# HGRN2 mixer block: the queue that stores each head's output, and the slots of the output-gate steps in the per-head schedule

A Trainium2 kernel in raw Bass, reviewed for correctness before it was run.

## The reference

~~~python
import jax, jax.numpy as jnp
from jax import lax
import numpy as np
D_MODEL = 1024
BATCH = 1
SEQ = 1024
DEPTH = 2
DEC_BATCH = 8
DEC_SEQ = 1
PAST_LEN = 4096
PAGE_SIZE = 128
N_META = 16
N_A_LAYERS = DEPTH // 2
N_B_LAYERS = DEPTH - N_A_LAYERS
HG_HEADS = 8
HG_KDIM = 128
HG_VDIM = D_MODEL // HG_HEADS
HG_FDIM = HG_HEADS * HG_KDIM
HG_CHUNK = 64
LB_FLOOR = 1e-30
MLA_HEADS = 8
KV_LORA = 256
Q_LORA = 384
NOPE_DIM = 128
ROPE_DIM = 64
V_DIM = 128
ROPE_THETA = 10000.0
ATTN_SCALE = (NOPE_DIM + ROPE_DIM) ** -0.5
Q_BLOCK = 128
MASK_VALUE = -1e30
D_FF = 4 * D_MODEL
EPS = 1e-6
kernel_name = "yoco_hgrn2_mla_decoder_step"
def rmsnorm(x, g):
    xf = x.astype(jnp.float32)
    y = xf * lax.rsqrt(jnp.mean(xf * xf, axis=-1, keepdims=True) + EPS)
    return (y * g.astype(jnp.float32)).astype(x.dtype)
def sq_relu_mlp(x, w_up, w_down):
    h = jax.nn.relu(x @ w_up)
    return (h * h) @ w_down
def rope(x, pos):
    half = ROPE_DIM // 2
    inv_freq = ROPE_THETA ** (-jnp.arange(half, dtype=jnp.float32) / half)
    ang = pos.astype(jnp.float32)[:, None] * inv_freq[None, :]
    shape = (ang.shape[0],) + (1,) * (x.ndim - 3) + (half,)
    cos = jnp.cos(ang).reshape(shape)
    sin = jnp.sin(ang).reshape(shape)
    xf = x.astype(jnp.float32)
    x1, x2 = xf[..., :half], xf[..., half:]
    return jnp.concatenate([x1 * cos - x2 * sin, x2 * cos + x1 * sin], axis=-1).astype(x.dtype)
def hgrn2_chunk(S0, q, logf, k, v):
    L = q.shape[1]
    b = jnp.cumsum(logf, axis=1)
    causal = jnp.tril(jnp.ones((L, L), dtype=bool))[None, :, :, None, None]
    diff = b[:, :, None] - b[:, None, :]
    decay = jnp.where(causal, jnp.exp(jnp.where(causal, diff, 0.0)), 0.0)
    scores = jnp.einsum('bthk,btshk,bshk->bhts', q, decay, k)
    out = (jnp.einsum('bthk,bhkv->bthv', q * jnp.exp(b), S0)
           + jnp.einsum('bhts,bshv->bthv', scores, v))
    b_last = b[:, -1]
    S = (jnp.exp(b_last)[..., None] * S0
         + jnp.einsum('bshk,bshv->bhkv', k * jnp.exp(b_last[:, None] - b), v))
    return S, out
def hgrn2_recurrence(S0, q, logf, k, v, n_lead):
    Bsz, L = q.shape[0], q.shape[1]
    S, out_lead = hgrn2_chunk(S0, q[:, :n_lead], logf[:, :n_lead], k[:, :n_lead], v[:, :n_lead])
    rest = L - n_lead
    if rest == 0:
        return S, out_lead
    n_chunks = rest // HG_CHUNK
    def to_chunks(t):
        t = t[:, n_lead:]
        return jnp.moveaxis(t.reshape((Bsz, n_chunks, HG_CHUNK) + t.shape[2:]), 1, 0)
    S, out_rest = lax.scan(lambda s, c: hgrn2_chunk(s, c[0], c[1], c[2], c[3]), S,
                           (to_chunks(q), to_chunks(logf), to_chunks(k), to_chunks(v)))
    out_rest = jnp.moveaxis(out_rest, 0, 1).reshape(Bsz, rest, HG_HEADS, HG_VDIM)
    return S, jnp.concatenate([out_lead, out_rest], axis=1)
def hgrn2_mixer(xn, S0, w_q, w_f, w_i, w_g, g_norm, w_o, lb, n_lead):
    Bsz, L, _ = xn.shape
    f32 = jnp.float32
    hk = (Bsz, L, HG_HEADS, HG_KDIM)
    hv = (Bsz, L, HG_HEADS, HG_VDIM)
    q = jax.nn.silu((xn @ w_q).astype(f32)).reshape(hk)
    z = (xn @ w_f).astype(f32).reshape(hk)
    lbh = lb.reshape(HG_HEADS, HG_KDIM)
    logf = jnp.logaddexp(jnp.log1p(-lbh) + jax.nn.log_sigmoid(z),
                         jnp.log(jnp.maximum(lbh, LB_FLOOR)))
    k = (1.0 - lbh) * jax.nn.sigmoid(-z)
    v = (xn @ w_i).astype(f32).reshape(hv)
    S, o = hgrn2_recurrence(S0.astype(f32), q, logf, k, v, n_lead)
    o = rmsnorm(o, g_norm.reshape(HG_HEADS, HG_VDIM))
    o = o * jax.nn.silu((xn @ w_g).astype(f32)).reshape(hv)
    return o.reshape(Bsz, L, D_MODEL).astype(xn.dtype) @ w_o, S.astype(S0.dtype)
def shared_kv(h, pos, norm_kv, w_dkv, kv_norm, w_kr):
    hn = rmsnorm(h, norm_kv)
    ckv = rmsnorm(hn @ w_dkv, kv_norm)
    krope = rope(hn @ w_kr, pos)
    return ckv, krope
def mla_queries(xn, pos, w_dq, q_norm, w_uq, w_uk):
    cq = rmsnorm(xn @ w_dq, q_norm)
    q = jnp.einsum('bsr,rhd->bshd', cq, w_uq)
    q_nope = q[..., :NOPE_DIM]
    q_rope = rope(q[..., NOPE_DIM:], pos)
    q_lat = jnp.einsum('bshn,rhn->bshr', q_nope, w_uk)
    return q_lat, q_rope
def mla_output(o_lat, w_uv, w_o):
    Bsz, L = o_lat.shape[0], o_lat.shape[1]
    o = jnp.einsum('bshr,rhv->bshv', o_lat, w_uv)
    return o.reshape(Bsz, L, MLA_HEADS * V_DIM) @ w_o
def mla_scores(q_lat, q_rope, ckv, krope):
    s = jnp.einsum('bqhr,bkr->bhqk', q_lat, ckv) + jnp.einsum('bqhp,bkp->bhqk', q_rope, krope)
    return s.astype(jnp.float32) * ATTN_SCALE
def attend_dense(q_lat, q_rope, q_pos, ckv, krope, k_pos):
    s = mla_scores(q_lat, q_rope, ckv, krope)
    s = jnp.where((k_pos[None, :] <= q_pos[:, None])[None, None], s, MASK_VALUE)
    p = jax.nn.softmax(s, axis=-1).astype(ckv.dtype)
    return jnp.einsum('bhqk,bkr->bqhr', p, ckv)
def trunk(h, pos, hg_state0, n_lead, attend, p):
    lbs = jax.nn.softmax(p["hg_lower_bounds"].astype(jnp.float32), axis=0)
    lbs = jnp.cumsum(lbs, axis=0) - lbs[0]
    new_states = []
    ckv = krope = None
    for layer in range(DEPTH):
        xn = rmsnorm(h, p["norm_mix"][layer])
        if layer < N_A_LAYERS:
            mix, s_new = hgrn2_mixer(xn, hg_state0[layer], p["hg_wq"][layer], p["hg_wf"][layer],
                                     p["hg_wi"][layer], p["hg_wg"][layer], p["hg_gnorm"][layer],
                                     p["hg_wo"][layer], lbs[layer], n_lead)
            new_states.append(s_new)
        else:
            j = layer - N_A_LAYERS
            q_lat, q_rope = mla_queries(xn, pos, p["w_dq"][j], p["q_norm"][j], p["w_uq"][j], p["w_uk"])
            mix = mla_output(attend(q_lat, q_rope, pos, ckv, krope), p["w_uv"], p["w_o"][j])
        h = h + mix.astype(h.dtype)
        h = h + sq_relu_mlp(rmsnorm(h, p["norm_mlp"][layer]), p["w_up"][layer], p["w_down"][layer])
        if layer == N_A_LAYERS - 1:
            ckv, krope = shared_kv(h, pos, p["norm_kv"], p["w_dkv"], p["kv_norm"], p["w_kr"])
    return rmsnorm(h, p["norm_final"]), jnp.stack(new_states), ckv, krope
def setup_inputs(seed: int = 0) -> dict:
    key = jax.random.key(seed)
    ks = iter(jax.random.split(key, 40))
    f32 = jnp.float32
    def w(shape, fan_in):
        return jax.random.normal(next(ks), shape, f32) * (fan_in ** -0.5)
    def gain(shape):
        return 1.0 + 0.02 * jax.random.normal(next(ks), shape, f32)
    n_pages = PAST_LEN // PAGE_SIZE
    n_phys = (DEC_BATCH * n_pages * 5) // 4
    x_prompt = jax.random.normal(next(ks), (BATCH, SEQ, D_MODEL), f32)
    x_sample = jax.random.normal(next(ks), (DEC_BATCH, DEC_SEQ, D_MODEL), f32)
    state_hgrn = 0.5 * jax.random.normal(next(ks), (N_A_LAYERS, DEC_BATCH, HG_HEADS, HG_KDIM, HG_VDIM), f32)
    cache_ckv = jax.random.normal(next(ks), (n_phys, PAGE_SIZE, KV_LORA), f32)
    cache_krope = jax.random.normal(next(ks), (n_phys, PAGE_SIZE, ROPE_DIM), f32)
    page_table = jax.random.permutation(next(ks), n_phys)[: DEC_BATCH * n_pages].reshape(
        DEC_BATCH, n_pages).astype(jnp.int32)
    return {
        "x_prompt": x_prompt,
        "x_sample": x_sample,
        "state_hgrn": state_hgrn,
        "cache_ckv": cache_ckv,
        "cache_krope": cache_krope,
        "page_table": page_table,
        "meta_tokens": jax.random.normal(next(ks), (N_META, D_MODEL), f32),
        "norm_mix": gain((DEPTH, D_MODEL)),
        "norm_mlp": gain((DEPTH, D_MODEL)),
        "norm_final": gain((D_MODEL,)),
        "hg_wq": w((N_A_LAYERS, D_MODEL, HG_FDIM), D_MODEL),
        "hg_wf": w((N_A_LAYERS, D_MODEL, HG_FDIM), D_MODEL),
        "hg_wi": w((N_A_LAYERS, D_MODEL, D_MODEL), D_MODEL),
        "hg_wg": w((N_A_LAYERS, D_MODEL, D_MODEL), D_MODEL),
        "hg_gnorm": gain((N_A_LAYERS, D_MODEL)),
        "hg_wo": w((N_A_LAYERS, D_MODEL, D_MODEL), D_MODEL),
        "hg_lower_bounds": jax.random.normal(next(ks), (N_A_LAYERS, HG_FDIM), f32),
        "norm_kv": gain((D_MODEL,)),
        "w_dkv": w((D_MODEL, KV_LORA), D_MODEL),
        "kv_norm": gain((KV_LORA,)),
        "w_kr": w((D_MODEL, ROPE_DIM), D_MODEL),
        "w_uk": w((KV_LORA, MLA_HEADS, NOPE_DIM), KV_LORA),
        "w_uv": w((KV_LORA, MLA_HEADS, V_DIM), KV_LORA),
        "w_dq": w((N_B_LAYERS, D_MODEL, Q_LORA), D_MODEL),
        "q_norm": gain((N_B_LAYERS, Q_LORA)),
        "w_uq": w((N_B_LAYERS, Q_LORA, MLA_HEADS, NOPE_DIM + ROPE_DIM), Q_LORA),
        "w_o": w((N_B_LAYERS, MLA_HEADS * V_DIM, D_MODEL), MLA_HEADS * V_DIM),
        "w_up": w((DEPTH, D_MODEL, D_FF), D_MODEL),
        "w_down": w((DEPTH, D_FF, D_MODEL), D_FF),
    }
def reference(x_prompt, x_sample, state_hgrn, cache_ckv, cache_krope, page_table,
              meta_tokens, norm_mix, norm_mlp, norm_final,
              hg_wq, hg_wf, hg_wi, hg_wg, hg_gnorm, hg_wo, hg_lower_bounds,
              norm_kv, w_dkv, kv_norm, w_kr, w_uk, w_uv,
              w_dq, q_norm, w_uq, w_o, w_up, w_down):
    p = dict(norm_mix=norm_mix, norm_mlp=norm_mlp, norm_final=norm_final,
             hg_wq=hg_wq, hg_wf=hg_wf, hg_wi=hg_wi, hg_wg=hg_wg, hg_gnorm=hg_gnorm, hg_wo=hg_wo,
             hg_lower_bounds=hg_lower_bounds, norm_kv=norm_kv, w_dkv=w_dkv, kv_norm=kv_norm,
             w_kr=w_kr, w_uk=w_uk, w_uv=w_uv, w_dq=w_dq, q_norm=q_norm, w_uq=w_uq, w_o=w_o,
             w_up=w_up, w_down=w_down)
    b_p, seq = x_prompt.shape[0], x_prompt.shape[1]
    meta = jnp.broadcast_to(meta_tokens.astype(x_prompt.dtype)[None], (b_p, N_META, D_MODEL))
    h_p = jnp.concatenate([meta, x_prompt], axis=1)
    pos_p = jnp.arange(N_META + seq, dtype=jnp.int32)
    s0_p = jnp.zeros((N_A_LAYERS, b_p, HG_HEADS, HG_KDIM, HG_VDIM), jnp.float32)
    n_blk = seq // Q_BLOCK
    def prompt_attend(q_lat, q_rope, pos, ckv, krope):
        o_meta = attend_dense(q_lat[:, :N_META], q_rope[:, :N_META], pos[:N_META],
                              ckv[:, :N_META], krope[:, :N_META], pos[:N_META])
        def blocks(t):
            t = t[:, N_META:]
            return jnp.moveaxis(t.reshape((b_p, n_blk, Q_BLOCK) + t.shape[2:]), 1, 0)
        o = lax.map(lambda a: attend_dense(a[0], a[1], a[2], ckv, krope, pos),
                    (blocks(q_lat), blocks(q_rope), pos[N_META:].reshape(n_blk, Q_BLOCK)))
        o = jnp.moveaxis(o, 0, 1).reshape(b_p, seq, MLA_HEADS, KV_LORA)
        return jnp.concatenate([o_meta, o], axis=1)
    out_p, state_hgrn_prompt, ckv_prompt, krope_prompt = trunk(h_p, pos_p, s0_p, N_META, prompt_attend, p)
    y_prompt = out_p[:, N_META:]
    b_s, dec = x_sample.shape[0], x_sample.shape[1]
    pos_s = PAST_LEN + jnp.arange(dec, dtype=jnp.int32)
    ckv_past = cache_ckv[page_table].reshape(b_s, -1, KV_LORA)
    krope_past = cache_krope[page_table].reshape(b_s, -1, ROPE_DIM)
    n_past = ckv_past.shape[1]
    def sample_attend(q_lat, q_rope, pos, ckv_new, krope_new):
        s_past = mla_scores(q_lat, q_rope, ckv_past, krope_past)
        s_new = mla_scores(q_lat, q_rope, ckv_new, krope_new)
        s_new = jnp.where((pos[None, :] <= pos[:, None])[None, None], s_new, MASK_VALUE)
        pr = jax.nn.softmax(jnp.concatenate([s_past, s_new], axis=-1), axis=-1).astype(ckv_new.dtype)
        return (jnp.einsum('bhqk,bkr->bqhr', pr[..., :n_past], ckv_past)
                + jnp.einsum('bhqk,bkr->bqhr', pr[..., n_past:], ckv_new))
    y_sample, state_hgrn_sample, ckv_sample, krope_sample = trunk(x_sample, pos_s, state_hgrn, dec,
                                                                  sample_attend, p)
    return (y_prompt, y_sample, state_hgrn_prompt, ckv_prompt, krope_prompt,
            state_hgrn_sample, ckv_sample, krope_sample)
_drawn_inputs = setup_inputs
def setup_inputs(seed=0):
    import zlib
    import numpy as np
    out = dict(_drawn_inputs(seed))
    spreads = {}
    factors = {'cache_ckv': 3.327,
     'cache_krope': 6.405,
     'norm_final': 2.854,
     'hg_gnorm': 4.97,
     'norm_kv': 2.803,
     'kv_norm': 2.908,
     'q_norm': 8.0}
    for name, (base, spread) in spreads.items():
        noise = np.random.default_rng([zlib.crc32(name.encode()), seed]).standard_normal(out[name].shape)
        drawn = base * np.exp(spread * noise) if base else spread * noise
        out[name] = __import__('jax').numpy.asarray(drawn.astype(out[name].dtype))
    for name, factor in factors.items():
        out[name] = (out[name] * factor).astype(out[name].dtype)
    return out
~~~

## The kernel before

This version passed the check below.

Parts that the change does not touch are left out, as marked.

~~~python
from contextlib import ExitStack
import numpy as np
import concourse.bass as bass
from concourse import mybir
F32 = mybir.dt.float32
F32R = mybir.dt.float32r
I32 = mybir.dt.int32
ALU = mybir.AluOpType
ACT = mybir.ActivationFunctionType
AX = mybir.AxisListType
P = 128
D = 1024
KD = D // P
SEQ, N_META, DEC = 1024, 16, 8
PROMPT = N_META + SEQ
NTOK = PROMPT + DEC
NB = 3
TC = 350
T = NB * TC
NT = -(-NTOK // P)
FULL = PROMPT // P
TAIL = PROMPT - FULL * P
LAST = NTOK - FULL * P
HEADS = 8
KV, QL, NOPE, ROPE = 256, 384, 128, 64
KC, KQ = KV // P, QL // P
D_FF = 4 * D
PAGE, PAST = 128, 4096
PAGES = PAST // PAGE
EPS = 1e-6
LB_FLOOR = 1e-30
ATTN_SCALE = (NOPE + ROPE) ** -0.5
MASKED = -1e30
WB = 1024
LEVELS = [1, 2, 4, 8, 16, 32, 64]
# ... lines 36 to 52 left out
def setup(nc, ctx, dram):
    k = Core()
    k.nc, k.dram = nc, dram
    def sb(name, shape, dt=F32):
        return ctx.enter_context(nc.sbuf_tensor(name, shape, dt))
    def sem(name):
        return ctx.enter_context(nc.semaphore(name))
# ... lines 60 to 72 left out
    k.G = ctx.enter_context(nc.psum_tensor("G", [P, 2, NB, 512], F32))
    k.M = ctx.enter_context(nc.psum_tensor("M", [P, 2, 512], F32))
# ... lines 75 to 102 left out
def alloc_x(k, mem, name):
    k.xg_hi = mem.enter_context(k.nc.sbuf_tensor(f"xg_hi{name}", [P, KD, T], F32R))
    k.xg_lo = mem.enter_context(k.nc.sbuf_tensor(f"xg_lo{name}", [P, KD, T], F32R))
# ... lines 106 to 108 left out
def split_blocks(k, pool, count, widths=(WB, WB)):
    nc, n0, per = k.nc, k.n_w, len(widths)
    assert n0 % 2 == 0 and per % 2 == 0 and count % per == 0
    with pool.Fori(0, count // per) as i:
        for j, width in enumerate(widths):
            slot, n = j % 2, i * per + n0 + j
# ... lines 115 to 124 left out
def rows_of(w, nk, c0, n, r0=0):
    return w[bass.ds(r0, nk * P), bass.ds(c0, n)].rearrange("(t p) n -> p t n", p=P)
ORDER = (("hi", "lo"), ("lo", "hi"), ("hi", "hi"))
def products(nc, outs, w, x, tiles, nk):
# ... lines 129 to 176 left out
def load_tokens(k):
    nc, dr = k.nc, k.dram
    xp = dr["x_prompt"][0]
    head = P - N_META
    with ExitStack() as mem:
        x_in = mem.enter_context(nc.sbuf_tensor("x_in", [P, NT, D], F32))
# ... lines 183 to 188 left out
        with nc.Block() as block:
            @block.sync
            def _(sp):
                sp.dma_start(x_in[0:N_META, 0, :], dr["meta_tokens"]).then_inc(first, 16)
                sp.dma_start(x_in[N_META:P, 0, :], xp[0:head, :]).then_inc(first, 16)
                sp.dma_start(x_in[:, 1:FULL, :], xp[head:head + (FULL - 1) * P, :].rearrange(
                    "(t p) d -> p t d", p=P)).then_inc(middle, 16)
                sp.dma_start(x_in[0:TAIL, FULL, :], xp[SEQ - TAIL:SEQ, :]).then_inc(last, 16)
# ... lines 197 to 239 left out
M_HEAD = 38
SLOTS = 16
# ... lines 242 to 248 left out
def hgrn(k):
# ... lines 250 to 254 left out
    wq, wf, wi, wg = (dr[n][0] for n in ("hg_wq", "hg_wf", "hg_wi", "hg_wg"))
    o_scratch = dr["o_scratch"]
    with ExitStack() as mem:
        def sb(name, shape, dt=F32):
            return mem.enter_context(nc.sbuf_tensor(name, shape, dt))
        qf = sb("qf", [P, 2, T])
        q_new, f_new = qf[:, 0, :], qf[:, 1, :]
        k_new, v_new, z_new, sig = (sb(n, [P, T]) for n in ("k_new", "v_new", "z_new", "sig"))
        Q, K, o_head = (sb(n, [P, T]) for n in ("Q", "K", "o_head"))
        gates = sb("gates", [P, n_gates])
        v_tok, k_tok = (sb(n, [P, NT, P]) for n in ("v_tok", "k_tok"))
        A = sb("A", [P, NT, P])
        S = sb("S", [P, NT + 1, P])
        s_old, s_new = (sb(n, [P, DEC, P]) for n in ("s_old", "s_new"))
        k_one = sb("k_one", [P, DEC, P])
        f_dec = sb("f_dec", [P, DEC])
        level_mask = sb("level_mask", [P, len(LEVELS), P], I32)
        lb = sb("lb", [P, KD, 5])
        g_head = sb("g_head", [P, KD])
        total, root, sq = K, Q, qf
        def sem(n):
            return k.sem("h_" + n)
        consts = sem("consts")
        lin = sem("lin")
        sigd = sem("sig")
        staged = sem("staged")
        level = sem("level")
        v_there, k_there = sem("v_tok"), sem("k_tok")
        k_one_there = sem("k_one")
        states = sem("states")
        o_there = sem("o_head")
        rooted = sem("rooted")
        o_ready = sem("o_ready")
        o_stored, s_stored, s_loaded = sem("o_stored"), sem("s_stored"), sem("s_loaded")
        zeroed = sem("zeroed")
        def use(h, u):
            return u % 2, h * M_HEAD + m0 + u
        def freed(h, u):
            return h * (M_HEAD // 2) + m_read[u % 2] + u // 2
        def chunk(c, n=P):
            return slice(c * P, c * P + n)
        with nc.Block() as block:
            @block.sync
            def _(sp):
                def head(i):
                    for slot, w in enumerate((wq, wf, wi, wg)):
                        load_block(k, sp, i * 4 + w0 + slot, slot % 2, KD, P, rows_of(w, KD, i * P, P))
                with sp.Fori(0, HEADS) as i:
                    head(i)
            @block.gpsimd
            def _(pool):
                split_blocks(k, pool, 4 * HEADS)
            @block.tensor
            def _(pe):
                x = act_parts(k.xg_hi, k.xg_lo)
                def gemm(i, slot):
                    j, part = slot // 4, slot % 4
                    n, g = i * 4 + w0 + j, i * 4 + g0 + 1 + j
                    if part == 0:
                        pe.wait_ge(k.w_split, n + 3)
                        pe.wait_ge(k.g_free, g - 1)
                    ins = products(nc, banks(k, (g0 + 1 + j) % 2), w_parts(k, j % 2, P), x,
                                   (2 * part, 2 * part + 1), KD)
                    if part == 3:
                        ins.then_inc(k.g_done, 1)
                        pe.wait_ge(k.g_done, g + 1)
                        pe.sem_inc(k.w_used, 1)
                def small(h, u, makers):
                    b, n = use(h, u)
                    wait_apart(k, pe, k.m_free[b], freed(h, u))
                    for make in makers:
                        ins = make(k.M[:, b, :])
                    ins.then_inc(k.m_done, 1)
                def turns(h, u, src):
                    for a in range(3):
                        tiles = range(4 * a, min(4 * a + 4, NT))
                        small(h, u + a, [lambda m, c=c: pe.transpose(
                            m[0:P if c < FULL else LAST, (c % 4) * P:(c % 4 + 1) * P],
                            src[:, chunk(c, P if c < FULL else LAST)], k.ident[:, :]) for c in tiles])
                def scores(h, u, lhs, rhs, tail):
                    for a in range(2):
                        small(h, u + a, [lambda m, c=c: nc.tensor.matmul(
                            m[:, (c % 4) * P:(c % 4 + 1) * P], lhs[:, chunk(c)], rhs[:, chunk(c)],
                            start=True, stop=True) for c in range(4 * a, 4 * a + 4)])
                    if tail:
                        small(h, u + 2, [lambda m: nc.tensor.matmul(
                            m[0:TAIL, 0:TAIL], lhs[:, chunk(FULL, TAIL)], rhs[:, chunk(FULL, TAIL)],
                            start=True, stop=True)])
                def outputs(m, c, n):
# ... lines 344 to 348 left out
                def rec(h, slot):
                    if slot == 0:
                        pe.wait_ge(staged, h + 1)
                        turns(h, 0, v_new)
                        scores(h, 3, k_new, q_new, True)
                    elif slot <= len(LEVELS):
                        li = slot - 1
                        pe.wait_ge(level, h * 8 + li + 1)
                        u = 6 + 3 * li if li < 4 else 18 + 2 * (li - 4)
                        scores(h, u, K, Q, li < 4)
                    elif slot == 8:
                        pe.wait_ge(level, h * 8 + 8)
                        turns(h, 24, K)
                    elif slot == 9:
                        pe.wait_ge(v_there, h + 1)
                        pe.wait_ge(k_there, h + 1)
# ... lines 365 to 368 left out
                        small(h, 29, [lambda m: nc.tensor.matmul(
                            m[:, 0:P], k_tok[0:TAIL, FULL, :], v_tok[0:TAIL, FULL, :],
                            start=True, stop=True)])
                    elif slot == 10:
                        pe.wait_ge(k_one_there, h + 1)
                        for a in range(2):
                            small(h, 30 + a, [lambda m, b=b: nc.tensor.matmul(
                                m[:, (b % 4) * P:(b % 4 + 1) * P], k_one[0:LAST, b, :],
                                v_tok[0:LAST, FULL, :], start=True, stop=True)
                                for b in range(4 * a, 4 * a + 4)])
                    elif slot == 12:
                        pe.wait_ge(states, h + 1)
                        for a in range(2):
                            small(h, 32 + a, [lambda m, c=c: outputs(m, c, P)
                                              for c in range(4 * a, 4 * a + 4)])
                        small(h, 34, [lambda m: outputs(m, FULL, TAIL)] + [
# ... lines 385 to 387 left out
                            for b in range(DEC)])
                    elif slot == 13:
                        pe.wait_ge(o_there, h + 1)
                        for c in range(NB):
# ... lines 392 to 400 left out
                for slot in range(4, SLOTS):
                    gemm(0, slot)
                with pe.Fori(0, HEADS - 1) as h:
                    both(h)
                for slot in range(SLOTS):
                    rec(HEADS - 1, slot)
            @block.scalar
            def _(act):
# ... lines 409 to 414 left out
                def load_states(h):
                    act.dma_start(s_old[:, :, :], dr["state_hgrn"][0, :, bass.ds(h, 1)].rearrange(
                        "b o k v -> k (b o) v")).then_inc(s_loaded, 16)
                def evac(i, j):
                    if j == 0:
                        act.wait_ge(lin, i * 3 + 1)
                        nc.scalar.activation(sig[:, :], q_new, ACT.Sigmoid).then_inc(sigd, 1)
                    elif j == 1:
                        act.wait_ge(lin, i * 3 + 2)
                        nc.scalar.activation(k_new[:, :], f_new, ACT.Sigmoid, scale=-1.0)
                        nc.scalar.activation(f_new, f_new, ACT.Sigmoid).then_inc(sigd, 1)
                    elif j == 3:
                        act.wait_ge(lin, i * 3 + 3)
                        nc.scalar.activation(sig[:, :], z_new[:, :], ACT.Sigmoid).then_inc(sigd, 1)
# ... lines 429 to 435 left out
                                                 ACT.Copy).then_inc(k.m_free[b], 1)
                        else:
                            nc.scalar.activation(dst[0:LAST, FULL, :], k.M[0:LAST, b, 0:P],
                                                 ACT.Copy).then_inc(k.m_free[b], 1)
                    act.wait_ge(k.m_free[b], freed(h, u + 2) + 1)
                    act.sem_inc(there, 1)
                def rec(h, slot):
                    if slot == 0:
                        from_turns(h, 0, v_tok, v_there)
                    elif slot == 8:
                        from_turns(h, 24, k_tok, k_there)
                    elif slot == 12:
                        act.wait_ge(states, h + 1)
                        act.dma_start(dr["state_hgrn_prompt"][0, 0, bass.ds(h, 1)].rearrange(
                            "o k v -> (o k) v"), S[:, NT, :]).then_inc(s_stored, 16)
                        act.dma_start(dr["state_hgrn_sample"][0, :, bass.ds(h, 1)].rearrange(
                            "b o k v -> k (b o) v"), s_new[:, :, :]).then_inc(s_stored, 16)
                        if not isinstance(h, int):
                            load_states(h + 1)
                        act.wait_ge(o_stored, h * 16)
                        for a in range(3):
                            b, n = use(h, 32 + a)
                            act.wait_ge(k.m_done, n + 1)
                            w = 4 * P if a < 2 else LAST
                            nc.scalar.activation(o_head[:, 4 * P * a:4 * P * a + w], k.M[:, b, 0:w],
                                                 ACT.Copy).then_inc(k.m_free[b], 1)
                        for b in range(2):
                            act.wait_ge(k.m_free[b], freed(h, 34) + (1 if b == 0 else 0))
                        nc.scalar.activation(Q[:, :], o_head[:, :], ACT.Square).then_inc(o_there, 1)
                    elif slot == 13:
                        for c in range(NB):
                            b, n = use(h, 35 + c)
                            act.wait_ge(k.m_done, n + 1)
                            ins = nc.scalar.activation(K[:, c * TC:(c + 1) * TC], k.M[:, b, 0:TC], ACT.Sqrt,
                                                       bias=k.eps[:, 0:1], scale=1.0 / P)
                            ins.then_inc(k.m_free[b], 1)
                        act.wait_ge(k.m_free[1], freed(h, 37) + 1)
                        act.wait_ge(k.m_free[0], freed(h, 36) + 1)
                        act.sem_inc(rooted, 1)
                    elif slot == 14:
                        act.wait_ge(o_ready, h + 1)
                        act.dma_start(o_scratch[bass.ds(h, 1)].rearrange("o p t -> (o p) t"),
                                      o_head[:, :]).then_inc(o_stored, 16)
                def both(h):
                    for slot in range(SLOTS):
                        rec(h, slot)
                        if slot == 0:
                            evac(h, 3)
                        elif slot in (4, 8) and not isinstance(h, int):
                            evac(h + 1, slot // 4 - 1)
                load_states(0)
                for j in range(2):
                    evac(0, j)
                with act.Fori(0, HEADS - 1) as h:
                    both(h)
                both(HEADS - 1)
                act.wait_ge(o_stored, 16 * HEADS)
                act.wait_ge(s_stored, 32 * HEADS)
            @block.vector
            def _(dve):
                link = Chain(dve, k.dve_chain, k.n_dve)
                nc.vector.memset(o_head[:, NTOK:T], 0.0).then_inc(zeroed, 1)
                nc.vector.memset(A[:, :, :], 0.0).then_inc(zeroed, 1)
                dve.wait_ge(zeroed, 2)
                norm_dve(k, dve, lambda t: k.h[:, t, :], lambda t: k.g_mix[:, 0, t:t + 1], KD, sq,
                         k.xg_hi, k.xg_lo, total[:, :], root[:, :], k.rstd[:, :], g0, sq0, x0, nn0)
                dve.wait_ge(consts, 48)
                raw, e, share, rest, floor = (lb[:, :, j] for j in range(5))
                link(nc.vector.tensor_tensor(e, raw, raw, ALU.subtract))
                link(nc.vector.tensor_scalar(e, e, 1.0, None, ALU.add))
                link(nc.vector.reciprocal(share, e))
                link(nc.vector.tensor_tensor(share, share, e, ALU.mult))
                link(nc.vector.tensor_tensor(e, share, share, ALU.subtract))
                link(nc.vector.tensor_scalar(rest, e, -1.0, 1.0, ALU.mult, ALU.add))
                link(nc.vector.tensor_scalar(floor, e, LB_FLOOR, None, ALU.max))
                def take(i, j):
                    g = i * 4 + g0 + 1 + j
                    dst = (q_new, f_new, v_new[:, :], z_new[:, :])[j]
                    dve.wait_ge(k.g_done, g + 1)
                    ins = nc.vector.tensor_tensor(in3(dst), tile(k, (g0 + 1 + j) % 2), in3(k.rstd[:, :]),
                                                  ALU.mult)
                    ins.then_inc(k.g_free, 1)
                    dve.wait_ge(k.g_free, g + 1)
                    dve.sem_inc(staged if j == 2 else lin, 1)
                def gate(i, j):
                    dve.wait_ge(sigd, i * 3 + (0, 1, None, 2)[j] + 1)
                    if j == 0:
                        link(nc.vector.tensor_tensor(q_new, q_new, sig[:, :], ALU.mult))
                    elif j == 1:
                        link(nc.vector.tensor_scalar(f_new, f_new, lb[:, bass.ds(i, 1), 3],
                                                     lb[:, bass.ds(i, 1), 4], ALU.mult, ALU.add))
                        link(nc.vector.tensor_scalar(k_new[:, :], k_new[:, :], lb[:, bass.ds(i, 1), 3], None,
                                                     ALU.mult))
                    else:
# ... lines 530 to 558 left out
                def rec(h, slot):
                    if slot == 0:
# ... lines 561 to 566 left out
                        select(h, 3, -1, True)
                    elif slot <= len(LEVELS):
                        li = slot - 1
                        m = LEVELS[li]
# ... lines 571 to 584 left out
                        dve.sem_inc(level, 1)
                    elif slot == 8:
                        dve.wait_ge(k_there, h + 1)
                        nc.vector.tensor_tensor(
                            k_one[0:LAST, :, :], k_tok[0:LAST, FULL:FULL + 1, :].broadcast_to([LAST, DEC, P]),
                            k.ident[0:LAST, TAIL:LAST].unsqueeze(2).broadcast_to([LAST, DEC, P]),
                            ALU.mult).then_inc(k_one_there, 1)
                    elif slot == 9:
                        whole, tail_gates = blocks_of(P), blocks_of(TAIL)
                        dve.wait_ge(s_stored, h * 32)
                        for c in range(NT):
                            b, n = use(h, 27 + c // 4)
                            dve.wait_ge(k.m_done, n + 1)
                            m = k.M[:, b, (c % 4) * P:(c % 4 + 1) * P]
                            gate = whole[:, c:c + 1] if c < FULL else tail_gates[:, FULL * P // TAIL:FULL * P // TAIL + 1]
                            if c == 0:
                                ins = nc.vector.tensor_copy(S[:, 1, :], m)
                            else:
                                ins = nc.vector.scalar_tensor_tensor(out=S[:, c + 1, :], in0=S[:, c, :], scalar=gate,
                                                                     in1=m, op0=ALU.mult, op1=ALU.add)
                            if c % 4 == 3 or c == FULL:
                                link(ins)
                                dve.sem_inc(k.m_free[b], 1)
                            else:
                                link(ins)
                    elif slot == 10:
                        dve.wait_ge(s_loaded, h * 16 + 16)
                        for c in range(DEC):
                            b, n = use(h, 30 + c // 4)
                            dve.wait_ge(k.m_done, n + 1)
                            ins = nc.vector.scalar_tensor_tensor(
                                out=s_new[:, c, :], in0=s_old[:, c, :], scalar=f_dec[:, c:c + 1],
                                in1=k.M[:, b, (c % 4) * P:(c % 4 + 1) * P], op0=ALU.mult, op1=ALU.add)
                            if c % 4 == 3:
                                ins.then_inc(k.m_free[b], 1)
                        dve.wait_ge(k.m_free[1], freed(h, 31) + 1)
                        dve.sem_inc(states, 1)
                    elif slot == 13:
                        dve.wait_ge(rooted, h + 1)
                        link(nc.vector.reciprocal(K[:, :], K[:, :]))
                        link(nc.vector.scalar_tensor_tensor(out=o_head[:, :], in0=o_head[:, :],
                                                            scalar=g_head[:, bass.ds(h, 1)], in1=K[:, :],
                                                            op0=ALU.mult, op1=ALU.mult))
                        link(nc.vector.tensor_tensor(o_head[:, :], o_head[:, :], z_new[:, :], ALU.mult))
                        dve.sem_inc(o_ready, 1)
                def both(h):
                    new = not isinstance(h, int)
                    for slot in range(SLOTS):
                        rec(h, slot)
                        if slot == 0:
                            take(h, 3)
                        elif slot == 1:
                            gate(h, 3)
                        elif new and slot % 4 == 0:
                            take(h + 1, slot // 4 - 1)
                        elif new and slot in (5, 9):
                            gate(h + 1, slot // 4 - 1)
                for j in range(3):
                    take(0, j)
                    if j < 2:
                        gate(0, j)
                with dve.Fori(0, HEADS - 1) as h:
                    link.enter(h, 0, REC_LINKS + 4)
                    both(h)
                link.leave(HEADS - 1)
                both(HEADS - 1)
                k.n_dve = link.base + link.n
    k.n_w += 4 * HEADS
    k.n_g += 4 * HEADS + 1
    k.n_m += M_HEAD * HEADS
    k.m_read = [n + M_HEAD // 2 * HEADS for n in m_read]
    k.n_sq += KD
    k.n_x += KD
    k.n_norm += 1
REC_LINKS = 27
def project_stored(k, scratch, w):
    nc = k.nc
    w0, g0, x0, loads = k.n_w, k.n_g, k.n_x, k.n_loads
    with ExitStack() as mem:
        o_in = mem.enter_context(nc.sbuf_tensor(f"o_in{w0}", [P, KD, T], F32))
        with nc.Block() as block:
            @block.sync
            def _(sp):
                with sp.Fori(0, KD // 2) as i:
                    for slot in range(2):
                        load_block(k, sp, i * 2 + w0 + slot, slot, KD, P, rows_of(w, KD, (i * 2 + slot) * P, P))
            @block.gpsimd
            def _(pool):
                split_blocks(k, pool, KD)
            @block.scalar
            def _(act):
# ... lines 676 to 683 left out
            def _(pe):
                x = act_parts(k.xg_hi, k.xg_lo)
                first_product(k, pe, w0, g0, 0, g0 % 2, x, x0, KD, P)
                block_product(k, pe, w0 + 1, g0 + 1, 1, (g0 + 1) % 2, x, KD, P)
                with pe.Fori(1, KD // 2) as i:
                    for slot in range(2):
                        block_product(k, pe, i * 2 + w0 + slot, i * 2 + g0 + slot, slot, (g0 + slot) % 2,
                                      x, KD, P)
            @block.vector
            def _(dve):
                for t in range(KD):
                    dve.wait_ge(k.hi_ready, x0 + t + 1)
                    nc.vector.tensor_tensor(k.xg_lo[:, t, :], o_in[:, t, :], k.xg_hi[:, t, :],
                                            ALU.subtract).then_inc(k.x_ready, 1)
                with dve.Fori(0, KD // 2) as i:
                    for slot in range(2):
                        add_tile(k, dve, i * 2 + g0 + slot, (g0 + slot) % 2, i * 2 + slot)
# ... lines 701 to 723 left out
def add_tile(k, dve, g, g_slot, t):
    dve.wait_ge(k.g_done, g + 1)
    h = k.h[:, bass.ds(t, 1), :].rearrange("p o (c n) -> p (o c) n", c=NB)
    k.nc.vector.tensor_tensor(h, h, tile(k, g_slot), ALU.add).then_inc(k.g_free, 1)
GROUP = 4
GROUPS = D_FF // (GROUP * P)
def mlp(k, layer):
# ... lines 731 to 734 left out
    with ExitStack() as mem:
        def sb(name, shape, dt=F32):
            return mem.enter_context(nc.sbuf_tensor(f"{name}_{layer}", shape, dt))
# ... lines 738 to 747 left out
        with nc.Block() as block:
            @block.sync
            def _(sp):
# ... lines 751 to 757 left out
                load_up(0, w0)
                with sp.Fori(0, GROUPS - 1) as g:
                    load_up(g + 1, w_at(g, "up_next"))
                    load_down(g, w_at(g, "down"))
# ... lines 762 to 766 left out
            def _(act):
# ... lines 768 to 773 left out
                group(0, 0)
                with act.Fori(0, GROUPS // 2 - 1) as i:
                    group(i * 2 + 1, 1)
                    group(i * 2 + 2, 0)
                group(GROUPS - 1, 1)
            @block.tensor
            def _(pe):
# ... lines 781 to 792 left out
                products_up(w0, g0 + 1, 1)
                with pe.Fori(0, GROUPS // 2 - 1) as i:
                    for half in range(2):
                        g = i * 2 + half
# ... lines 797 to 803 left out
            def _(dve):
# ... lines 805 to 823 left out
                take_up(0, 0, g0 + 1)
                with dve.Fori(0, GROUPS // 2 - 1) as i:
                    for half in range(2):
                        g = i * 2 + half
# ... lines 828 to 841 left out
def alloc_keys(k, mem):
    keys = Keys()
    def sb(name, shape, dt=F32):
        return mem.enter_context(k.nc.sbuf_tensor(name, shape, dt))
# ... lines 846 to 861 left out
def latents(k, keys):
# ... lines 863 to 865 left out
    G_NORM, G_C, G_R, G_TURN, G_CN = 0, 1, 3, 4, 5
    cos, sin, rot = keys.cos, keys.sin, keys.rot
    with ExitStack() as mem:
        def sb(name, shape, dt=F32):
            return mem.enter_context(nc.sbuf_tensor(name, shape, dt))
# ... lines 871 to 1009 left out
def query_latent(k):
    nc, dr = k.nc, k.dram
    w0, g0, sq0, x0, nn0 = k.n_w, k.n_g, k.n_sq, k.n_x, k.n_norm
    with ExitStack() as mem:
        def sb(name, shape, dt=F32):
            return mem.enter_context(nc.sbuf_tensor(name, shape, dt))
# ... lines 1016 to 1067 left out
G_ATT = 5 + NT
M_ATT = 14
ATT_LINKS = 31
# ... lines 1071 to 1074 left out
def prompt_attention(k, keys, scratch):
# ... lines 1076 to 1090 left out
    with ExitStack() as mem:
        def sb(name, shape, dt=F32):
            return mem.enter_context(nc.sbuf_tensor(name, shape, dt))
# ... lines 1094 to 1097 left out
        causal = sb("causal", [P, P])
        o_head = sb("a_o_head", [P, T])
        top, bottom, total, share = (sb(n, [P, NT]) for n in ("top", "bottom", "row_sum", "share"))
        def sem(n):
# ... lines 1102 to 1112 left out
        o_there = sem("o_there")
        o_stored = sem("o_stored")
        def g_of(h, j):
            return h * G_ATT + g0 + j, (g0 + j) % 2
# ... lines 1117 to 1122 left out
        with nc.Block() as block:
            @block.sync
            def _(sp):
                with sp.Fori(0, HEADS) as h:
                    n = h * 4 + w0
                    uq = w_uq[:, bass.ds(h, 1), :].rearrange("(t p) o n -> p t (o n)", p=P)
                    load_block(k, sp, n, 0, KQ, NOPE, uq[:, :, 0:NOPE])
                    load_block(k, sp, n + 1, 1, KQ, ROPE, uq[:, :, NOPE:NOPE + ROPE])
                    for j, w in enumerate((w_uk, w_uv)):
                        load_block(k, sp, n + 2 + j, j, KC, P,
                                   w[:, bass.ds(h, 1), :].rearrange("(t p) o n -> p t (o n)", p=P))
            @block.gpsimd
            def _(pool):
                split_blocks(k, pool, 4 * HEADS, (KQ * NOPE, KQ * ROPE, KC * P, KC * P))
            @block.tensor
            def _(pe):
# ... lines 1139 to 1202 left out
                pe.wait_ge(consts, 16)
                with pe.Fori(0, HEADS) as h:
                    head_products(h)
                    pe.wait_ge(ready, h + 1)
# ... lines 1207 to 1218 left out
            def _(act):
# ... lines 1220 to 1223 left out
                def exps(h, i):
# ... lines 1225 to 1227 left out
                    nc.scalar.activation(prob[0:n, i % 2, 0:n_keys(i)], flat[:, 0:n_keys(i)], ACT.Exp,
                                         bias=bottom[0:n, i:i + 1], scale=ATTN_SCALE,
                                         accum_out=total[0:n, i:i + 1]).then_inc(exp_there, 1)
                with act.Fori(0, HEADS) as h:
                    high(q32, qn["hi"], lin, h * 2 + 1)
                    g, slot = g_of(h, 2)
# ... lines 1234 to 1249 left out
                    act.wait_ge(k.g_free, h * G_ATT + g0 + G_ATT)
                    act.dma_start(scratch[bass.ds(h, 1), :, 0:PROMPT].rearrange("o p t -> (o p) t"),
                                  o_head[:, 0:PROMPT]).then_inc(o_stored, 16)
                act.wait_ge(o_stored, 16 * HEADS)
            @block.vector
            def _(dve):
# ... lines 1256 to 1263 left out
                def head_parts(h):
                    out_of(h, 0, q32, P, k.rstd[:, :], lin)
                    out_of(h, 1, qr32, ROPE, k.rstd[0:ROPE, :], lin)
                    nc.vector.tensor_copy(k.q_one[:, bass.ds(h, 1), :], q32[:, PROMPT:NTOK].unsqueeze(1))
                    dve.wait_ge(hi, h * 4 + 1)
                    nc.vector.tensor_tensor(qn["lo"], q32, qn["hi"], ALU.subtract)
# ... lines 1270 to 1280 left out
                    dve.sem_inc(roped, 1)
                    nc.vector.tensor_copy(k.qr_one[:, bass.ds(h, 1), :], turned[:, PROMPT:NTOK].unsqueeze(1))
                    dve.wait_ge(hi, h * 4 + 3)
                    nc.vector.tensor_tensor(qr[ROPE:P, :], turned, qr[0:ROPE, :], ALU.subtract).then_inc(ready, 1)
# ... lines 1285 to 1301 left out
                def shares(h, i):
# ... lines 1303 to 1306 left out
                    nc.vector.tensor_scalar(p, p, share[0:n, i:i + 1], None, ALU.mult).then_inc(prob_there, 1)
                with dve.Fori(0, HEADS) as h:
                    link.enter(h, 0, ATT_LINKS)
                    head_parts(h)
                    dve.wait_ge(o_stored, h * 16)
                    maxima(h, 0)
                    shares(h, 0)
                    for i in range(NT):
# ... lines 1315 to 1323 left out
                        slot = g_of(h, 5 + i)[1]
                        nc.vector.tensor_copy(o_head[:, i * P:i * P + rows(i)],
                                              k.G[:, slot, 0, 0:rows(i)]).then_inc(k.g_free, 1)
                        if i + 1 < NT:
# ... lines 1328 to 1343 left out
SPAN = 4
SPANS = PAGES // SPAN
ONE_LINKS = 3
KEYS_OF = PAGES * PAGE
def sample_attention(k, scratch):
    nc, dr = k.nc, k.dram
    n_phys = dr["cache_ckv"].shape[0]
    with ExitStack() as mem:
        def sb(name, shape, dt=F32):
            return mem.enter_context(nc.sbuf_tensor(name, shape, dt))
# ... lines 1354 to 1389 left out
        S, W = bank(0), bank(1)
        TURN_AT = (PAGES + 1) * HEADS
        with nc.Block() as block:
            @block.sync
            def _(sp):
                def load(b, half):
                    for s in range(SPANS):
                        span = range(s * SPAN, (s + 1) * SPAN)
                        at = [sp.value_load(table[0:1, bass.ds(b * PAGES + j, 1)], min_val=0, max_val=n_phys - 1)
                              for j in span]
                        for j, page in zip(span, at):
                            for dst, src in ((pages, dr["cache_ckv"]), (ropes, dr["cache_krope"])):
                                sp.dma_start(dst[:, half, j, :], src[bass.ds(page, 1), :, :].rearrange(
                                    "o p n -> (o p) n")).then_inc(page_in[half][s], 16)
                sp.dma_start(table[:, :], dr["page_table"].rearrange("b (o n) -> o (b n)", o=1)).then_inc(table_in, 16)
                sp.wait_ge(table_in, 16)
                load(0, 0)
                load(1, 1)
                with sp.Fori(0, DEC // 2 - 1) as i:
                    for half in range(2):
                        sp.wait_ge(valued, i * 2 + half + 1)
# ... lines 1411 to 1417 left out
            def _(act):
# ... lines 1419 to 1435 left out
                sample(-1, 1, True, False)
                with act.Fori(0, DEC // 2 - 1) as i:
                    for half in range(2):
                        sample(i * 2 + half, half, True, True)
# ... lines 1440 to 1446 left out
            def _(pe):
# ... lines 1448 to 1536 left out
                sample(-1, 1, True, False)
                with pe.Fori(0, DEC // 2 - 1) as i:
                    for half in range(2):
                        sample(i * 2 + half, half, True, True)
# ... lines 1541 to 1550 left out
            def _(dve):
# ... lines 1552 to 1574 left out
                def sample(b, half, scores, soft):
                    if scores:
                        nc.vector.tensor_copy(q_now[:, 1 - half, 0:KC, :].unsqueeze(2),
                                              q_lat[:, :, bass.ds(b + 1, 1), :])
                        nc.vector.tensor_copy(q_now[:, 1 - half, KC:KC + 2, :].unsqueeze(2),
                                              q_rope[:, :, bass.ds(b + 1, 1), :]).then_inc(q_there, 1)
                    if soft:
                        nc.vector.tensor_copy(own_now[:, half, :].unsqueeze(1), own[:, bass.ds(b, 1), :])
                        nc.vector.tensor_copy(score[:, half, KEYS_OF:KEYS_OF + 1], own_score[:, bass.ds(b, 1)])
                        link(nc.vector.tensor_copy(tops[:, half, SPANS:SPANS + 1], own_score[:, bass.ds(b, 1)]))
# ... lines 1585 to 1624 left out
def finish(k):
# ... lines 1626 to 1629 left out
    with ExitStack() as mem:
        def sb(name, shape, dt=F32):
            return mem.enter_context(nc.sbuf_tensor(name, shape, dt))
        sq, total, root, y = sb("y_sq", [P, 2, T]), sb("y_total", [P, T]), sb("y_root", [P, T]), sb("y", [P, NT, D])
        normed, stored, y_there = k.sem("y_normed"), k.sem("y_stored"), k.sem("y_there")
        with nc.Block() as block:
            @block.sync
            def _(sp):
                for t in range(NT):
                    sp.wait_ge(y_there, t + 1)
                    if t == 0:
                        sp.dma_start(yp[0:head, :], y[N_META:P, 0, :]).then_inc(stored, 16)
                    elif t < FULL:
                        sp.dma_start(yp[head + (t - 1) * P:head + t * P, :], y[:, t, :]).then_inc(stored, 16)
                    else:
                        sp.dma_start(yp[SEQ - TAIL:SEQ, :], y[0:TAIL, t, :]).then_inc(stored, 16)
# ... lines 1646 to 1711 left out
OUTPUTS = {
# ... lines 1713 to 1721 left out
def constants():
# ... lines 1723 to 1731 left out
    return {
        "ident": np.eye(P, dtype=np.float32),
        "cos": np.tile(np.cos(angle), (2, 1)).astype(np.float32),
        "sin": np.tile(np.sin(angle), (2, 1)).astype(np.float32),
# ... lines 1736 to 1739 left out
def kernel(**inputs):
# ... lines 1741 to 1744 left out
    dram = {n[3:]: nc.dram_tensor(n, a.shape, mybir.dt.from_np(a.dtype), kind="ExternalInput").ap()
            for n, a in arrays.items()}
    for n, shape in OUTPUTS.items():
        dram[n] = nc.dram_tensor(f"out_{n}", shape, F32, kind="ExternalOutput").ap()
    for n in ("o_scratch", "a_scratch"):
        dram[n] = nc.dram_tensor(n, (HEADS, P, T), F32, kind="Internal").ap()
# ... lines 1751 to 1754 left out
~~~

## The change

The store of each head's `o_head` to `o_scratch` moves from the scalar engine's queue to the sync engine's. The scalar engine then no longer stands still for the final normalisation of a head before it starts the next one. The sync engine issues the weight loads of two heads first, then alternates the loads of head `i` with the store of head `i - 2`. The evacuation and gating of the fourth product (`wg`) move one slot later on the scalar and vector engines, so that the first level of the recurrence reaches the tensor engine sooner.

~~~diff
--- before.py
+++ after.py
@@ -298,10 +298,19 @@
             def _(sp):
                 def head(i):
                     for slot, w in enumerate((wq, wf, wi, wg)):
                         load_block(k, sp, i * 4 + w0 + slot, slot % 2, KD, P, rows_of(w, KD, i * P, P))
-                with sp.Fori(0, HEADS) as i:
+                def store(h):
+                    sp.wait_ge(o_ready, h + 1)
+                    sp.dma_start(o_scratch[bass.ds(h, 1)].rearrange("o p t -> (o p) t"),
+                                 o_head[:, :]).then_inc(o_stored, 16)
+                head(0)
+                head(1)
+                with sp.Fori(2, HEADS) as i:
                     head(i)
+                    store(i - 2)
+                store(HEADS - 2)
+                store(HEADS - 1)
             @block.gpsimd
             def _(pool):
                 split_blocks(k, pool, 4 * HEADS)
             @block.tensor
@@ -471,16 +480,12 @@
                             ins.then_inc(k.m_free[b], 1)
                         act.wait_ge(k.m_free[1], freed(h, 37) + 1)
                         act.wait_ge(k.m_free[0], freed(h, 36) + 1)
                         act.sem_inc(rooted, 1)
-                    elif slot == 14:
-                        act.wait_ge(o_ready, h + 1)
-                        act.dma_start(o_scratch[bass.ds(h, 1)].rearrange("o p t -> (o p) t"),
-                                      o_head[:, :]).then_inc(o_stored, 16)
                 def both(h):
                     for slot in range(SLOTS):
                         rec(h, slot)
-                        if slot == 0:
+                        if slot == 1:
                             evac(h, 3)
                         elif slot in (4, 8) and not isinstance(h, int):
                             evac(h + 1, slot // 4 - 1)
                 load_states(0)
@@ -630,11 +635,11 @@
                 def both(h):
                     new = not isinstance(h, int)
                     for slot in range(SLOTS):
                         rec(h, slot)
-                        if slot == 0:
+                        if slot == 1:
                             take(h, 3)
-                        elif slot == 1:
+                        elif slot == 2:
                             gate(h, 3)
                         elif new and slot % 4 == 0:
                             take(h + 1, slot // 4 - 1)
                         elif new and slot in (5, 9):
~~~

## The check

The check is the build for the chip, then a run in the instruction-level simulator with its race detector on. The run must end, and the outputs must be finite and agree with the reference within bounds. The ways it can end:

A. it passes
B. a data race: two accesses to the same memory (SBUF, PSUM or DRAM) that nothing orders, a PSUM bank conflict among them
C. a semaphore race: a wait that different increments can meet, or an increment or clear that is not ordered with a wait and can change what the wait sees
D. deadlock or hang: instructions wait on each other for ever, whether the build finds the cycle, the simulator stops, or the run times out
E. NaN or inf turns up in an output or on the way
F. wrong values: finite, but they differ from the reference by more than the check allows
G. a read of memory that was never written or still holds another tile's data, or an access out of bounds
H. the build refuses the kernel: no space, an operand or instruction that the hardware rules do not allow, or a check of the builder such as low-precision accumulation
I. the chip stops the program with an error

## The review, before the run

**Sync engine as a new link (deadlock).** This place deserves the least trust, because weight loads now queue behind a wait on the vector engine.
- Trip `i` issues loads `4i..4i+3`, then waits `o_ready >= i - 1`. The omitted `load_block` is taken to wait until block `n-2` is split, and the split of `n-2` to wait until block `n-4` is used.
- For `i = 2`, load 11 needs the split of 9, which needs block 7 used. That is `gemm(1, 15)`, at the end of the tensor engine's `both(0)`. It needs only blocks 4 to 7, which `head(1)` loads before any store.
- `store(0)` needs slot 13 of the vector engine's `both(0)`.
- The scalar engine first needs `store(0)` at slot 12 of head 1, `act.wait_ge(o_stored, h * 16)`. All of head 2's loads are already issued by then.
- If a load waited instead for block `n-2` to be used, load 11 would need `gemm(2, 7)`. That is at slot 7 of `both(1)`, still before slot 12.
- In general `store(h)` needs heads up to `h+1`, and `head(h+3)` behind it is first used in `both(h+2)`. No cycle.

**Store counts.** Trips 2 to 7 store heads 0 to 5, and the two trailing calls store 6 and 7. Eight stores of 16 meet `act.wait_ge(o_stored, 16 * HEADS)`. That wait still stands before the block ends, so scratch and SBUF are safe for the next phase.

**`o_head`.** The scalar engine writes it at slot 12, and the vector engine rewrites it after `rooted`. The chain is waited before `o_ready`, and the sync engine waits on `o_ready` before the DMA. The next writer waits for `h * 16`, which is stores 0 to `h-1`. The next `o_ready` lies behind that wait, so two stores are never in flight on `o_stored`. This avoids the partial-count hazard that the Trainium skill gives under "DMA: Bandwidth & Descriptors". The padding columns are still cleared by the initial memset.

**Ordering lost by dropping the scalar engine's `o_ready` wait.**
- `v_tok` at the next slot 0 waits on `m_done` from transposes that follow the tensor engine's earlier reads.
- `sig` in `evac(h, 3)` waits on `lin` from `take(h, 3)`, which follows slot 13 of the previous head.
- `k_new` and `f_new` wait on `lin`.
- `k_tok` is ordered through `level` and `m_done`.
- `o_head` is ordered through `o_stored`, and `Q` and `K` through `states` and `o_there`. Nothing leaned on the removed wait alone.

**Moved gate steps.**
- The scalar engine's `rec` does nothing at slot 1, so its order is unchanged.
- On the vector engine the order becomes `rec 0, rec 1, take 3, rec 2, gate 3`. `take(h + 1, 0)` stays at slot 4 and `gate(h + 1, 0)` at slot 5. `lin` and `sigd` still run 3h+1, 3h+2, 3h+3.
- `sig` is not rewritten before `gate(h, 3)` has read it, since the next `evac` needs slot 4's `lin`.
- `z_new` was last read at slot 13 of the previous head, on the same engine behind chained waits.
- The body keeps the same links, so `REC_LINKS + 4` still matches.

**PSUM.** `gemm(h+1, 0..3)` writes the half freed by `take(h, 2)`. The half of `(h, 3)` is next written at slot 4, behind `pe.wait_ge(k.g_free, g - 1)`. `take(h, 3)` now comes after `rec(h, 1)`, which needs the tensor engine's slot 1 at most, so neither waits on the other in a ring. `M` use and free order is unchanged.

**Build.** Integer arguments to `load_block` and `bass.ds` have precedents (`load_up(0, w0)`, `both(HEADS - 1)`). A loop starting above 0 exists in `pe.Fori(1, KD // 2)`. `i - 2` covers 0 to 5, inside the eight rows; a subtraction in a DMA address is the one form with no precedent in the code shown. Shapes and dtypes of the store are as before.

**Numerics.** No arithmetic changed.

Chances: A 0.90, B 0.03, C 0.01, D 0.03, E 0.003, F 0.01, G 0.003, H 0.012, I 0.002.

Forecast: A.

## The result

The version failed with a data race.

~~~text
RaceCondition: Single-core race (core 0)
WRITE(z_new) without proper synchronization with prior op READ(z_new) which is Activation instruction #35, but this WRITE is only synchronized with Activation instructions through #34.
Prior Instruction I-1509 : ACT Activation wait:S[h_lin]>=R[Activation_tmp_1506] out=[dt.float32@sig_set:[[1050, 128], [1, 1050]]] in=[dt.float32@z_new_set:[[1050, 128], [1, 1050]], 0, 1, 0] func=ActivationFunctionType.Sigmoid  update:S[h_sig]++1
Current Instruction I-1793 : DVE TensorTensor wait:S[g_done]>=R[DVE_tmp_1790] out=[dt.float32@z_new_set:[[1050, 128], [1, 1050]]] in=[dt.float32@G_set+1536:[[3072, 128], [512, 3], [1, 350]], dt.float32@rstd_set:[[1050, 128], [1, 1050]]] op=AluOpType.mult  update:S[g_free]++1
~~~

## The repair

A later version passed the same check. Against the failing version:

~~~diff
--- before.py
+++ after.py
@@ -634,19 +634,19 @@
                         dve.sem_inc(o_ready, 1)
                 def both(h):
                     new = not isinstance(h, int)
                     for slot in range(SLOTS):
                         rec(h, slot)
                         if slot == 1:
                             take(h, 3)
                         elif slot == 2:
                             gate(h, 3)
-                        elif new and slot % 4 == 0:
+                        elif new and slot in (4, 8, 12):
                             take(h + 1, slot // 4 - 1)
                         elif new and slot in (5, 9):
                             gate(h + 1, slot // 4 - 1)
                 for j in range(3):
                     take(0, j)
                     if j < 2:
                         gate(0, j)
                 with dve.Fori(0, HEADS - 1) as h:
                     link.enter(h, 0, REC_LINKS + 4)
~~~

## Why

**The fault.** It lies in the vector engine's `both(h)`, in the interplay of two branches. Before the change, `if slot == 0: take(h, 3)` stood above `elif new and slot % 4 == 0: take(h + 1, slot // 4 - 1)`. The first branch caught slot 0, so the second ran only at slots 4, 8 and 12. The change moved the first test to `slot == 1`. Slot 0 now falls through: `0 % 4 == 0` is true and `0 // 4 - 1` is -1. Every trip of the loop, where `new` is true, therefore also runs `take(h + 1, -1)`.

**Why it builds.** In `take`, `j = -1` gives `g = (h + 1) * 4 + g0 + 1 - 1`, which is `h * 4 + g0 + 4`. That is exactly the `g` of `take(h, 3)`. The destination tuple indexed with -1 is `z_new[:, :]`, and `(g0 + 1 + j) % 2` names the same half of `G`. The semaphore is `lin`, because `j` is not 2. The stray call is thus a full duplicate of `take(h, 3)`, one slot earlier. `take` uses no `link`, so `REC_LINKS + 4` does not notice it.

**How the message comes about.** Count trip 0.
- `take(0, 0)` and `take(0, 1)` bring `lin` to 2; `take(0, 2)` raises `staged`.
- The stray take at slot 0 writes `z_new` and raises `lin` to 3.
- The scalar engine's `evac(0, 3)` waits `lin, i * 3 + 3`, which is 3. It passes and runs the Sigmoid that reads `z_new` into `sig`. This is the form of I-1509.
- At slot 1 the vector engine runs `take(0, 3)` and writes `z_new` again. Its first wait on that Sigmoid is `sigd` in `gate(h, 3)`, at slot 2.

So nothing orders the second write after the read, which is what the tool states. A stray take of the next trip does not fit: it stands behind `dve.wait_ge(rooted, h + 1)` of slot 13, which follows the Sigmoid on the scalar engine. The message itself names no trip; the count shows only that trip 0 suffices.

**Further damage behind it.** After slot 1 of trip 0, `lin` is 4 instead of 3. `evac(1, 0)` waits for 4, so it can read `q_new` before `take(1, 0)` has written it, and can overwrite `sig` before `gate(0, 3)` has read it. The scalar engine does nothing in `rec` between slots 1 and 4, so nothing else holds it. The surplus grows by one each trip. `g_free` gains the same surplus, which weakens `pe.wait_ge(k.g_free, g - 1)` and the self-wait in `take`. None of this later damage was seen in a run.

**The repair.** Its one changed line, `elif new and slot in (4, 8, 12):`, excludes slot 0. Each product is again taken exactly once, and a trip's takes again raise `lin` three times and `g_free` four times. This is a cure: the duplicate write and both surplus counts are gone. Nothing was silenced by an added wait.

**What has nothing to do with it.** The repaired version keeps the store on the sync engine, the loads of two heads first, the dropped `o_ready` wait on the scalar engine, and the later slots of `evac(h, 3)`, `take(h, 3)` and `gate(h, 3)`, and it passes. The scalar engine's branch was an explicit `slot in (4, 8)`, so the same move did no harm there.

**Not settled.** Whether the tensor engine could overwrite a half of `G` before it is taken depends on its `both`, which is among the lines left out.

## On a chip

It could do harm on a chip: the page "Trainium Architecture — The Big Picture" calls unsynchronised concurrent access to the same memory a real hazard. The reported rewrite of `z_new` may store the same values again, but by the code's counts the surplus on `lin` lets `evac(1, 0)` use an old `q_new` and overwrite `sig` early, which would give wrong values without an error (not run).

## The review in hindsight

The review missed the fault at this step: "On the vector engine the order becomes `rec 0, rec 1, take 3, rec 2, gate 3`. `take(h + 1, 0)` stays at slot 4". It assumed that the unchanged branch `slot % 4 == 0` still begins at slot 4. It had begun there only because `if slot == 0` stood above it. Evaluating the chain for slot 0 gives `take(h + 1, -1)`, and Python's index -1 turns that into a second write of `z_new`. All these lines were printed.

Later closures rest on the same assumption, among them these two. "`lin` and `sigd` still run 3h+1, 3h+2, 3h+3" was asserted without adding up the calls of `take`; sixteen slots walked once give five takes per trip instead of four, and the extra one raises `lin` (the count of `sigd` was right). "`sig` is not rewritten before `gate(h, 3)` has read it, since the next `evac` needs slot 4's `lin`" fails because slot 0 already supplies the extra count.

The place named as least trustworthy, the sync engine's stores, is kept by the repair and passes. The conclusion that nothing leaned alone on the scalar engine's removed `o_ready` wait is consistent with that run.

## What to carry to other kernels

When a change edits one test in an if/elif chain over slots, write out the chosen branch for every slot value, the values that the old test used to catch above all. A condition such as `slot % 4 == 0` may have been right only because an earlier branch shadowed 0. A computed index of -1 is valid in Python and can silently repeat another call, so count the calls and semaphore increments per trip again after any such move.
